# A change to a kernel

A Trainium2 kernel in raw Bass. Each change is traced through the code before it is run; then its result is given, and at the end why.

## The inputs

From the reference program:

~~~python
D_MODEL = 1024
BATCH = 1
SEQ = 512
DEPTH = 1
DEC_BATCH = 1
DEC_SEQ = 64
PAST_LEN = 512
CHUNK = 64
SSM_WIDTH = D_MODEL
SSM_GROUP = 16
SSM_GROUPS = SSM_WIDTH // SSM_GROUP
SSM_STATE = 64
N_HEADS = 16
HEAD_DIM = 64
N_KV_HEADS = 4
Q_PER_KV = N_HEADS // N_KV_HEADS
ATT_WIDTH = N_HEADS * HEAD_DIM
KV_WIDTH = N_KV_HEADS * HEAD_DIM
WINDOW = 128
WIN_CHUNKS = WINDOW // CHUNK
N_MEM = 256
X_HEADS = 4
X_HEAD_DIM = D_MODEL // X_HEADS
X_WIDTH = X_HEADS * X_HEAD_DIM
D_FF = 4 * D_MODEL
EPS = 1e-6
NEG_INF = -1e30
OFF_Q = SSM_WIDTH
OFF_K = OFF_Q + ATT_WIDTH
OFF_V = OFF_K + KV_WIDTH
OFF_GS = OFF_V + KV_WIDTH
OFF_GA = OFF_GS + D_MODEL
IN_WIDTH = OFF_GA + D_MODEL
kernel_name = "hybrid_s5_swa_streaming_step"
~~~

The reference program's inputs, by name, type and shape:

~~~text
x_prompt: float32 [1, 512, 1024]
x_sample: float32 [1, 64, 1024]
mem_prompt: float32 [1, 256, 1024]
cache_win_k: float32 [1, 1, 128, 4, 64]
cache_win_v: float32 [1, 1, 128, 4, 64]
state_ssm_re: float32 [1, 1, 64, 64]
state_ssm_im: float32 [1, 1, 64, 64]
cache_mem_k: float32 [1, 1, 256, 4, 256]
cache_mem_v: float32 [1, 1, 256, 4, 256]
norm_mix_pre: float32 [1, 1024]
norm_mix_post: float32 [1, 1024]
w_in: float32 [1, 1024, 4608]
ssm_a_re: float32 [1, 64, 64]
ssm_a_im: float32 [1, 64, 64]
ssm_log_dt: float32 [1, 64]
ssm_b_re: float32 [1, 64, 64, 16]
ssm_b_im: float32 [1, 64, 64, 16]
ssm_c_re: float32 [1, 64, 16, 64]
ssm_c_im: float32 [1, 64, 16, 64]
ssm_d: float32 [1, 1024]
w_glu: float32 [1, 1024, 1024]
attn_sinks: float32 [1, 16]
p_ssm: float32 [1, 1024, 1024]
p_att: float32 [1, 1024, 1024]
w_out: float32 [1, 1024, 1024]
norm_x_pre: float32 [1, 1024]
norm_x_post: float32 [1, 1024]
norm_mem: float32 [1, 1024]
w_xq: float32 [1, 1024, 1024]
w_xk: float32 [1, 1024, 1024]
w_xv: float32 [1, 1024, 1024]
w_xo: float32 [1, 1024, 1024]
norm_ff_pre: float32 [1, 1024]
norm_ff_post: float32 [1, 1024]
w_ff1: float32 [1, 1024, 4096]
w_ff2: float32 [1, 4096, 1024]
~~~

## The kernel

This version passes the check below. Parts that the changes do not touch are left out, as marked.

~~~python
import math
from contextlib import ExitStack
import concourse.bass as bass
from concourse import mybir
F32 = mybir.dt.float32
F32R = mybir.dt.float32r
I32 = mybir.dt.int32
ACT = mybir.ActivationFunctionType
ALU = mybir.AluOpType
AX = mybir.AxisListType
P = 128
D = 1024
KT = D // P
TP, TS = 512, 64
TT = TP + TS
# ... lines 16 to 20 left out
KV = NKV * HD
PAIRS = 32
SB = 4
NB = TT // SB
NBP = TP // SB
PB = 4
MAGIC = 1.5 * 2.0 ** 23
TWO_PI = 2 * math.pi
C1 = 6.28125
C2 = 0.0019350051879882812
C3 = TWO_PI - C1 - C2
T_Z, T_PATT, T_GLU, T_PSSM, T_WOUT = 0, 36, 44, 52, 60
T_XK, T_XV, T_XQ, T_XO, T_FF = 68, 76, 84, 92, 100
# ... lines 34 to 41 stand in the diff
class Chain:
    def __init__(self, eng, sem):
        self.eng, self.sem, self.base, self.k, self.i, self.per = eng, sem, 0, 0, None, 0
# ... lines 45 to 48 left out
    def enter(self, i, first, per):
        self.base += self.k - first * per
        self.k, self.i, self.per, self.first = 0, i, per, first
    def leave(self, end):
        assert self.k == self.per, (self.k, self.per)
        self.base += end * self.per
        self.k, self.i = 0, None
def build(nc, a):
    ds = bass.ds
    ctx = ExitStack()
    with ctx:
# ... lines 60 to 70 left out
        ident = at(0, "ident", [P, P])
        ones = at(512, "ones", [P, P])
        gains = at(1024, "gains", [P, 64])
        eps = at(1280, "eps", [P, 1])
        halfpi = at(1312, "halfpi", [P, 1])
        sink = at(1344, "sink", [P, 8])
        cidx = at(1376, "cidx", [P, NB])
        cmask = at(1952, "cmask", [P, NB])
        fin = at(2528, "fin", [P, 2, PAIRS, 2])
        init = at(3040, "init", [P, 2, PAIRS])
# ... lines 81 to 96 left out
        sq = at(N0, "sq", [P, 2, TT])
        raw = at(N0 + 2 * TT * 4, "raw", [P, 2, TT])
# ... lines 99 to 110 left out
        def nxt(name, shape, dt=F32):
            n = 4
            for s in shape[1:]:
                n *= s
            r = at(off[0], name, shape, dt)
            off[0] += (n + 31) // 32 * 32
            return r
# ... lines 118 to 139 stand in the diff
        npwi = at(N0 + 4 * TT * 4 + 1024, "npwi", [P, 5, PAIRS])
        thl = at(N0 + 4 * TT * 4 + 1664, "thl", [P, 3, PAIRS])
        earg = raw
# ... lines 143 to 146 left out
        vp = nxt("vp", [P, 9, KV])
        bias = nxt("bias", [P, 8, 192])
# ... lines 149 to 156 left out
        kout = nxt("kout", [P, 2, KV])
        fout = nxt("fout", [PAIRS, 4, P])
# ... lines 159 to 162 left out
        bH = at(S0, "bH", [P, KT, TT], F32R)
        bL = at(S0 + KT * TT * 4, "bL", [P, KT, TT], F32R)
# ... lines 165 to 183 left out
        gp = ctx.enter_context(nc.psum_tensor("gp", [P, 4, 512], F32))
        sp_ = ctx.enter_context(nc.psum_tensor("sp", [P, 4, 512], F32))
        x_copy = nc.dram_tensor("x_scratch", (P, KT * TT), F32).ap()
# ... lines 187 to 192 stand in the diff
        x_spilled = sem("x_spilled")
        x_back = sem("x_back")
        v_read = sem("v_read")
# ... lines 196 to 208 left out
        state_stored = sem("state_stored")
# ... lines 210 to 213 left out
        evac_act = sem("evac_act")
        evac_dve = sem("evac_dve")
        in_h = sem("in_h")
        in_l = sem("in_l")
        raw_ready = sem("raw_ready")
# ... lines 219 to 247 left out
        tab_ps = sem("tab_ps")
        xtab_cp = sem("xtab_cp")
        toep_cp = sem("toep_cp")
# ... lines 251 to 257 stand in the diff
        y_evac = sem("y_evac")
        gelu_done = sem("gelu_done")
        fin_ps = sem("fin_ps")
        fin_cp = sem("fin_cp")
        va_ps = sem("va_ps")
        va_cp = sem("va_cp")
# ... lines 264 to 320 left out
        def _(sp):
# ... lines 322 to 325 left out
            for i, (t0, n) in enumerate(tok):
                src = a["x_prompt"][0, t0:t0 + n, :] if i < 4 else a["x_sample"][0]
# ... lines 328 to 333 left out
            for i, name in enumerate(("ssm_a_re", "ssm_a_im", None, "state_ssm_re", "state_ssm_im")):
                if name:
                    src = a[name][0] if len(a[name].shape) == 3 else a[name][0, 0]
# ... lines 337 to 353 left out
            for t0, name in ((T_PATT, "p_att"), (T_GLU, "w_glu"), (T_PSSM, "p_ssm"), (T_WOUT, "w_out"), (T_XK, "w_xk"),
                             (T_XV, "w_xv"), (T_XQ, "w_xq"), (T_XO, "w_xo")):
                for j in range(8):
                    load_w(t0 + j, j % 2, w_of[name][:, :, j * P:(j + 1) * P])
                    if t0 == T_PATT and j >= 3:
                        load_gate = j - 3
                        if load_gate == 0:
# ... lines 361 to 363 left out
                            sp.wait_ge(y_ps, 8)
# ... lines 365 to 390 left out
            for h in range(2):
# ... lines 392 to 394 left out
                sp.dma_start(a["y_sample"][0][:, c], yst[0:TS, 4, c]).then_inc(stored, 16)
            sp.wait_ge(stored, 16 * 6)
            sp.wait_ge(state_stored, 16 * 8)
            sp.wait_ge(mem_stored, 16 * 2)
        @block.gpsimd
        def _(pool):
# ... lines 401 to 405 left out
            seq(g.tensor_scalar(cmask[:], cidx[:], 1.0, 0.0, ALU.min, ALU.add))
            seq(g.memset(ident[:], 0.0))
            g.affine_select(out=ident[:], in_=ident[:], compare_op=ALU.not_equal, fill=1.0, base=0,
# ... lines 409 to 415 stand in the diff
            def phase_args(m):
                sh = [P, PB, NB]
                th = bk(thl[:, 0, ds(PB * m, PB)], sh)
                tl = bk(thl[:, 1, ds(PB * m, PB)], sh)
                ci = cidx[:].unsqueeze(1).broadcast_to(sh)
                e0 = earg[:, 0].rearrange("p (j c) -> p j c", j=PB)
                e1 = earg[:, 1].rearrange("p (j c) -> p j c", j=PB)
# ... lines 423 to 427 left out
                g.tensor_tensor(e0, e0, e1, ALU.add).then_inc(earg_ready, 1)
            def in_table(m):
                pool.wait_ge(tab_ps, m)
                sh = [P, PB, SB, 16]
                for c, (f0, f1, op) in enumerate(((0, 1, ALU.subtract), (1, 0, ALU.add))):
                    for i, (f, b) in enumerate(((f0, 0), (f1, 1))):
                        fa = fb[:, f, :, ds(PB * m, PB)].rearrange("p s j -> p j s").unsqueeze(3).broadcast_to(sh)
                        ba = btab[:, b, :, ds(PB * m, PB)].rearrange("p k j -> p j k").unsqueeze(2).broadcast_to(sh)
                        last = g.tensor_tensor(prod[:, i, :, 0:SB, :], fa, ba, ALU.mult)
# ... lines 437 to 448 stand in the diff
                    for i, (f, b) in enumerate((f0, f1)):
                        fa = f[:, :, ds(PB * m, PB)].rearrange("p s j -> p j s").unsqueeze(3).broadcast_to(sh)
                        ca = ctab[:, b, ds(PB * m, PB), :].unsqueeze(2).broadcast_to(sh)
                        last = g.tensor_tensor(prod[:, i], fa, ca, ALU.mult)
# ... lines 453 to 458 left out
                last.then_inc(tab_ready, 1)
                pool.wait_ge(tab_ready, m + 1)
# ... lines 461 to 476 stand in the diff
            pool.wait_ge(in_h, KT)
            phase_args(0)
            for m in range(PAIRS // PB):
# ... lines 480 to 487 stand in the diff
                    phase_args(m + 1)
            pool.wait_ge(gemm_done, T_PATT)
            for j in range(2):
                r = slice(64 * j, 64 * j + 64)
# ... lines 492 to 494 left out
            for half in range(2):
                there = slice(64 - 64 * half, 128 - 64 * half)
                g.tensor_copy(kx[64 * half:64 * half + 64], z[there, 16:18, :]).then_inc(kx_ready, 1)
                pool.wait_ge(kx_ready, half + 1)
            pool.wait_ge(va_cp, 6)
            for half in range(2):
                there = slice(64 - 64 * half, 128 - 64 * half)
                g.tensor_copy(ksx[64 * half:64 * half + 64], ks[there]).then_inc(kx_ready, 1)
                pool.wait_ge(kx_ready, half + 3)
            def sum_squares(n):
                for k in range(1, KT):
                    pool.wait_ge(sq_ready, SQUARES[n] + k + 1)
                    g.tensor_tensor(acc[:], acc[:], sq[:, k % 2], ALU.add).then_inc(sq_used, 1)
# ... lines 508 to 511 left out
            for k in range(KT):
                pool.wait_ge(x_part, k + 1)
                g.tensor_tensor(x[:, k, :], x[:, k, :], raw[:, k % 2, :], ALU.add).then_inc(x_done, 1)
# ... lines 515 to 518 left out
        def _(act):
            seq = Chain(act, act_seq)
            s_ = nc.scalar
            def split_h(t, j):
                w, s = j % 2, j % 4
                act.wait_ge(w_loaded[w], 8 * (t - w) + 16)
                if not isinstance(t, int) or t >= 4:
                    act.wait_ge(gemm_done, t - 3)
                s_.activation(wH[s][:], wraw[w][:], ACT.Copy).then_inc(wh_done, 1)
            def result(j):
                return gp[:, 2 * (j % 2):2 * (j % 2) + 2, 0:HT]
# ... lines 530 to 540 left out
            def row_h(i):
                t0, n = tok[i]
# ... lines 543 to 546 left out
                last.then_inc(xh_done, 1) if i < 4 else last.then_inc(in_h, KT)
# ... lines 548 to 550 left out
            s_.activation(gains[:], sp_[:, 3, 0:64], ACT.Copy).then_inc(g_cp, 1)
# ... lines 552 to 559 left out
            def square(n, src, k):
                if k == 0:
                    if n > 1:
                        act.wait_ge(sum_ps, n - 1)
                    s_.activation(acc[:], src, ACT.Square).then_inc(sq_ready, 1)
                else:
                    if k > 2:
                        act.wait_ge(sq_used, ADDS[n] + k - 2)
                    s_.activation(sq[:, k % 2], src, ACT.Square).then_inc(sq_ready, 1)
            def square_for_pe(src, k):
                if k >= 2:
                    act.wait_ge(x4_used, k - 1)
                s_.activation(sq[:, k % 2], src, ACT.Square).then_inc(sq_ready, 1)
# ... lines 573 to 576 left out
            def keep_rstd(n, i):
                act.wait_ge(rstd_ps, n)
                s_.activation(halves(rs[:]), sp_[:, 0:2, 0:HT], ACT.Copy).then_inc(rs_ready, 1)
            def cut_x(gain, k):
                s_.activation(aH[:, k, :], x[:, k, :], ACT.Copy, scale=gains[:, 8 * gain + k:8 * gain + k + 1]).then_inc(in_h, 1)
            n_raw = [0]
            def cut_h(dst, src):
                n_raw[0] += 1
                act.wait_ge(raw_ready, n_raw[0])
                s_.activation(dst, src, ACT.Copy).then_inc(in_h, 1)
            def evac_z(t, j):
                act.wait_ge(gemm_done, t + 1)
                if 8 <= t < 16:
                    q = q4[:, (t - 8) // 2, :, (t % 2) * CH:(t % 2 + 1) * CH]
# ... lines 591 to 596 stand in the diff
                split_h(t + AHEAD, t + AHEAD)
                if t == 0:
                    act.wait_ge(st_ps, 1)
                    s_.activation(dz[:, 0:5, :], sp_[:, 3, 0:160].rearrange("p (i r) -> p i r", i=5), ACT.Copy).then_inc(st_cp, 1)
                if t == 1:
                    act.wait_ge(st_ps, 2)
                    for c in range(2):
                        for q in range(2):
                            src = sp_[0:64, 2 * c + q, :].rearrange("p (r g k) -> p g r k", g=2, k=16)
# ... lines 606 to 610 left out
                if t == 2:
                    act.wait_ge(st_ps, 3)
                    s_.activation(btab[:].rearrange("p c k r -> p c (k r)"), sp_[:, 0:2, :], ACT.Copy).then_inc(st_cp, 1)
# ... lines 614 to 617 left out
                    s_.activation(dz[:, 12], dz[:, 9], ACT.Sin, scale=-0.5, bias=halfpi[:, 0:1]).then_inc(disc_a, 1)
                evac_z(t, t)
                for i in {3: (0, 1), 4: (2, 3), 5: (4,)}.get(t, ()):
                    t0, n = tok[i]
                    for kh in range(2):
                        act.wait_ge(xt_ps, 2 * i + kh + 1)
                        src = sp_[:, (2 * i + kh) % 4, :].rearrange("p (k c) -> p k c", k=4)[:, :, 0:n]
# ... lines 625 to 646 stand in the diff
                    act.wait_ge(gate_stored[j % 2], 8 * (n - j % 2))
# ... lines 648 to 668 stand in the diff
            with nc.allow_non_contiguous_dma(reason="16 sinks, once"):
                for j in range(2):
                    for par in range(2):
                        src = a["attn_sinks"][0].rearrange("(r j p) -> j p r", j=2, p=2)[j, par]
                        act.dma_start(sink[64 * j:64 * j + 64, 4 * par:4 * par + 4],
                                      src.partition_broadcast(64)).then_inc(sink_loaded, 16)
            for i in range(5):
                act.wait_ge(va_ps, i + 1)
                n = 2 if i < 4 else 1
                rows_ = P if i < 4 else TS
                s_.activation(vp[0:rows_, 2 * i:2 * i + n, :],
                              gp[0:rows_, i % 4, 0:n * KV].rearrange("p (i c) -> p i c", i=n), ACT.Copy).then_inc(va_cp, 1)
            act.wait_ge(va_ps, 6)
            s_.activation(kout[:, 0, :], gp[:, 1, 0:KV], ACT.Copy)
            s_.activation(kout[0:TS, 1, :], gp[0:TS, 1, KV:2 * KV], ACT.Copy)
# ... lines 684 to 690 stand in the diff
            act.dma_start(a["win_k_sample"][0, 0, 64:128].rearrange(flat), kout[0:TS, 1, :]).then_inc(state_stored, 16)
            act.dma_start(a["win_v_prompt"][0, 0].rearrange(flat), vp[:, 6, :]).then_inc(state_stored, 16)
            act.dma_start(a["win_v_sample"][0, 0, 64:128].rearrange(flat), vp[0:TS, 8, :]).then_inc(state_stored, 16)
            for i, name in enumerate(("ssm_re_prompt", "ssm_im_prompt", "ssm_re_sample", "ssm_im_sample")):
                act.dma_start(a[name][0, 0].rearrange("(r g) p -> r (g p)", g=2), fout[:, i, :]).then_inc(state_stored, 16)
            def soften(n, b, c0):
                act.wait_ge(m_ready, n + 1)
                for i in range(8):
                    last = s_.activation(sc[b][:, i, c0:192], sc[b][:, i, c0:192], ACT.Exp, bias=negm[:, b, i:i + 1],
                                         accum_out=den[:, b, i:i + 1])
# ... lines 701 to 707 left out
            def band_step(n, b, wide=True, before=True, c0=0):
                for h in range(2):
                    if wide:
                        act.wait_ge(pt_ps, 2 * n + h + 1)
                        s_.activation(pta[b][:, 4 * h:4 * h + 4, :],
                                      sp_[:, 0, :].rearrange("p (i c) -> p i c", i=4), ACT.Copy).then_inc(pta_cp, 1)
                    if h == 0 and before:
                        turned(n - 1)
                if c0 is not None:
                    soften(n + 1, 1 - b, c0)
            soften(0, 0, 128)
            band_step(0, 0, wide=False, before=False, c0=64)
            band_step(1, 1)
            with act.Fori(1, 3) as i:
                for b in range(2):
                    band_step(2 * i + b, b)
# ... lines 724 to 728 left out
            act.wait_ge(state_stored, 16 * 8)
            for k in range(KT):
                s_.activation(aH[:, k, :].rearrange("p (n q) -> p n q", q=CH), att_slab(k), ACT.Copy).then_inc(in_h, 1)
# ... lines 732 to 736 left out
            for j in range(8):
                split_h(T_PATT + j + AHEAD, j + AHEAD)
                if j == 0:
                    gate_sig(0)
                    act.wait_ge(y_evac, 9)
# ... lines 742 to 748 stand in the diff
                split_h(T_GLU + j + AHEAD, j + AHEAD)
                act.wait_ge(gemm_done, T_GLU + j + 1)
                s_.activation(halves(raw[:, j % 2]), result(j), ACT.Sigmoid).then_inc(evac_act, 1)
                cut_h(aH[:, j, :], sq[:, j % 2])
# ... lines 753 to 772 left out
            for j in range(8):
# ... lines 774 to 776 left out
                s_.activation(halves(o[:, j, :]), result(j), ACT.Copy).then_inc(evac_act, 1)
                act.wait_ge(evac_act, ACT_BEFORE[T_WOUT] + j + 1)
# ... lines 779 to 784 left out
            def evac_mem(t, j):
# ... lines 786 to 788 left out
                dst = mkT[:, j, :] if t < T_XV else mvT[:, j % 2, :]
                s_.activation(dst, gp[:, 2 * (j % 2), 0:NMEM], ACT.Copy).then_inc(evac_act, 1)
# ... lines 791 to 802 left out
            for i in range(4):
                act.wait_ge(smk_ps, i + 1)
                s_.activation(smkT[:, 2 * i:2 * i + 2, :],
                              sp_[:, 2 + i % 2, :].rearrange("p (k c) -> p k c", k=2), ACT.Copy).then_inc(smk_cp, 1)
# ... lines 807 to 821 left out
            def cross_out(i):
                t0, n = tok[i]
# ... lines 824 to 878 left out
        def _(dve):
            seq = Chain(dve, dve_seq)
            v = nc.vector
            def split_l(t, j):
                w, s = j % 2, j % 4
                dve.wait_ge(wh_done, t + 1)
                v.tensor_tensor(wL[s][:], wraw[w][:], wH[s][:], ALU.subtract).then_inc(wl_done, 1)
            def result(j):
                return gp[:, 2 * (j % 2):2 * (j % 2) + 2, 0:HT]
# ... lines 888 to 890 left out
            def cut_l(dst, src, h):
                n_in[0] += 1
                dve.wait_ge(in_h, n_in[0])
                v.tensor_tensor(dst, src, h, ALU.subtract).then_inc(in_l, 1)
# ... lines 895 to 904 left out
            def row_l(i):
                t0, n = tok[i]
# ... lines 907 to 967 left out
            for t in range(8):
# ... lines 969 to 1010 left out
                if t == 4:
# ... lines 1012 to 1032 left out
                    tt(d(21), pw[:, 0, 4, :], init[:, 1], ALU.mult)
                    tt(d(22), pw[:, 1, 4, :], init[:, 0], ALU.mult)
                    v.tensor_tensor(a4init[:, 1], d(21), d(22), ALU.add).then_inc(coef_ready, 1)
                    dve.wait_ge(st_ps, 3)
# ... lines 1037 to 1061 stand in the diff
                for i, c in ((0, 0), (2, 1)):
# ... lines 1063 to 1122 stand in the diff
                for j in range(2):
                    head = 4 * (i % 4) + 2 * j + i // 4
                    r = slice(64 * j, 64 * j + 64)
                    last = v.tensor_scalar(bias[r, i, :], dist[r, :], -2.0 ** (-8.0 * (head + 1) / 16), None, ALU.mult)
# ... lines 1127 to 1173 left out
            band_step(8, 0, ahead=False)
            dve.wait_ge(state_stored, 16 * 8)
            for k in range(KT):
# ... lines 1177 to 1183 stand in the diff
            for j in range(8):
# ... lines 1185 to 1191 stand in the diff
                dve.wait_ge(gsig_ready, 8 + j + 1)
                dve.wait_ge(gemm_done, T_PSSM + j + 1)
                v.tensor_tensor(halves(sq[:, j % 2]), result(j), halves(gsig[:, j % 2]), ALU.mult).then_inc(evac_dve, 1)
                dve.wait_ge(evac_dve, 8 + j + 1)
                dve.wait_ge(in_l, n_in[0])
                v.tensor_tensor(raw[:, j % 2], sq[:, j % 2], m1[:, j, :], ALU.add).then_inc(raw_ready, 1)
# ... lines 1198 to 1216 left out
            def kv_out(i):
                dve.wait_ge(kvt_ps, i + 1)
                dst = mk if i < 8 else mv
# ... lines 1220 to 1235 left out
            for j in range(8):
# ... lines 1237 to 1239 left out
                v.tensor_tensor(halves(xq[:, j, :]), result(j), halves(rs[:]), ALU.mult).then_inc(evac_dve, 1)
            def cross_max(i):
# ... lines 1242 to 1247 left out
                ps = gp[0:n, 2 * (i % 2):2 * (i % 2) + 2, :].rearrange("p b (h c) -> p b h c", h=2)
# ... lines 1249 to 1260 left out
            for i in range(5):
# ... lines 1262 to 1265 left out
                t0, n = tok[i]
# ... lines 1267 to 1305 left out
        def _(pe):
            mm = nc.tensor.matmul
            tr = nc.tensor.transpose
# ... lines 1309 to 1352 left out
            def z_slab(t, j, ready=None):
                free = None if isinstance(t, int) and t < 2 else (evac_act, t - 1)
                gemm(t, j, aH, aL, free, ready, ((0, 256), (256, 320)) if isinstance(t, int) and 8 <= t < 16 else ((0, HT), (HT, HT)))
            for t in range(8):
# ... lines 1357 to 1377 left out
                for i in {3: (0, 1), 4: (2, 3), 5: (4,)}.get(t, ()):
# ... lines 1379 to 1381 left out
                    for kh in range(2):
                        if i >= 2:
                            pe.wait_ge(xt_cp, 2 * i + kh - 3)
                        for k in range(4):
# ... lines 1386 to 1433 stand in the diff
                    pe.wait_ge(s_read, n)
                for kv in range(4):
                    for par in range(2):
                        r = slice(64 * par, 64 * par + 64)
# ... lines 1438 to 1441 left out
            def k_keys(n, c0):
                c = slice(CH * n - 2 * CH + c0, CH * n + CH)
# ... lines 1444 to 1462 stand in the diff
                    pe.wait_ge(va_cp, i // 2 - 3)
                n = P if i < 8 else TS
                for h in range(2):
                    last = tr(gp[0:n, (i // 2) % 4, (i % 2) * KV + h * P:(i % 2) * KV + (h + 1) * P],
                              z[:, 18 + h, CH * i:CH * i + n], ident[:])
                if i % 2 or i == 8:
                    last.then_inc(va_ps, 1)
            pe.wait_ge(cache_loaded, 32)
            pe.wait_ge(va_cp, 3)
            for h in range(2):
                tr(gp[:, 1, h * P:(h + 1) * P], z[:, 16 + h, TP - P:TP], ident[:])
                tr(gp[0:TS, 1, KV + h * P:KV + (h + 1) * P], z[:, 16 + h, TP:TT], ident[:])
                last = tr(gp[:, 2, h * P:(h + 1) * P], ck[:, h * P:(h + 1) * P], ident[:])
# ... lines 1476 to 1485 stand in the diff
                if not isinstance(n, int) or n >= 1:
                    pe.wait_ge(att_done, n)
                else:
                    pe.wait_ge(va_cp, 7)
# ... lines 1490 to 1492 left out
            def band_step(n, b, wide, narrow, v_wide, v_narrow, scores):
# ... lines 1494 to 1517 left out
                if narrow:
                    pe.wait_ge(ptb_cp, 2 if isinstance(n, int) and n == 0 else 2 * n)
# ... lines 1520 to 1528 left out
            def v_pair(n):
                return lambda c: vp[:, ds(n, 1), c].rearrange("p o c -> p (o c)")
            def v_one(n):
                return lambda c: vp[0:64, ds(n, 1), c].rearrange("p o c -> p (o c)")
            band_scores(1, 1, 64, k_keys(1, 64))
            pe.wait_ge(y_evac, 9)
            band_step(0, 0, False, True, None, v_one(0), lambda: band_scores(2, 0, 0, k_keys(2, 0)))
            band_step(1, 1, True, False, v_pair(0), None, lambda: band_scores(3, 1, 0, k_keys(3, 0)))
            for n in range(2, 6):
                band_step(n, n % 2, True, True, v_pair(n - 2), v_one(n),
                          lambda: band_scores(n + 2, n % 2, 0, k_keys(n + 2, 0)))
# ... lines 1540 to 1564 left out
            def kv_turn(i):
                pe.wait_ge(evac_act, ACT_BEFORE[T_XK] + i + 1)
                if i >= 2:
                    pe.wait_ge(kvt_cp, i - 1)
                src = mkT[:, i, :] if i < 8 else mvT[:, i % 2, :]
# ... lines 1570 to 1596 left out
            def cross_scores(i):
                t0, n = tok[i]
# ... lines 1599 to 1693 left out
            for k in range(KT):
# ... lines 1695 to 1697 left out
                for i, (t0, n) in enumerate(tok):
                    dst = gp[0:n, 2 * (k % 2) + i // 4, (i % 4) * P:(i % 4 + 1) * P]
# ... lines 1700 to 1726 left out
~~~

## The check

Each version is built for the chip and then run in the instruction-level simulator with its race detector on. The run must end, and the outputs must be finite and agree with the reference within bounds. A version can fail by a data race, a semaphore race, a deadlock, NaN or inf, wrong values, a read of memory that it has not written, or a refusal by the build. The simulator fills memory that was never written with NaN and refuses most reads of bytes that still belong to an earlier tile.

## Change 1, to the kernel above

~~~diff
--- before.py
+++ after.py
@@ -34,8 +34,7 @@
 QUARTERS = 4
 T_END = T_FF + 16 * QUARTERS
 AHEAD = 3
-SSM_SLABS = {m: list(range(12 + 4 * m, 16 + 4 * m)) for m in range(-1, 5)}
-SSM_SLABS[5], SSM_SLABS[6] = [32, 33], [34, 35]
+SSM_SLABS = {m: list(range(12 + 3 * m, 15 + 3 * m)) for m in range(8)}
 G_MIX_PRE, G_MIX_POST, G_X_PRE, G_X_POST, G_MEM, G_FF_PRE, G_FF_POST, G_D = range(8)
 VEC_ROWS = ("norm_mix_pre", "norm_mix_post", "norm_x_pre", "norm_x_post", "norm_mem", "norm_ff_pre", "norm_ff_post",
             "ssm_d")
@@ -118,22 +117,23 @@
         btab = nxt("btab", [P, 2, 16, PAIRS])
         ctab = nxt("ctab", [P, 2, PAIRS, 16])
         pw = nxt("pw", [P, 2, 5, PAIRS])
-        xm = nxt("xm", [P, 2, PB, SB, 32])
+        xm = nxt("xm", [P, 2, SB, PB, 32])
         zm = [nxt("zm0", [P, 2, PB, SB + 1, 32])]
         dz = at(off[0], "dz", [P, 32, PAIRS])
-        xt = nxt("xt", [P, 2, PB, P])
-        toep = [nxt("toep0", [P, PB, P])]
+        xt = nxt("xt", [P, 2, SB, P])
+        toep = [nxt("toep0", [P, P])]
         rho = [nxt("rho0", [P, PB, NB])]
         prod = nxt("prod", [P, 2, PB, SB + 1, 16])
         braw = at(off[0], "braw", [PAIRS, 2, P, 16])
         rot = nxt("rot", [P, 4, PB, NB])
         hs = nxt("hs", [P, 2, PB, NB + 1])
-        ub, er, ei = ([nxt(f"{n}0", [P, PB, NB])] for n in ("ub", "er", "ei"))
+        er, ei = ([nxt(f"{n}0", [P, PB, NB])] for n in ("er", "ei"))
         assert off[0] <= S0 + 52700, off[0] - S0
         off[0] = X0
         zm.append(nxt("zm1", [P, 2, PB, SB + 1, 32]))
-        toep.append(nxt("toep1", [P, PB, P]))
-        for n, l in (("rho", rho), ("ub", ub), ("er", er), ("ei", ei)):
+        zm.append(nxt("zm2", [P, 2, PB, SB + 1, 32]))
+        toep.append(nxt("toep1", [P, P]))
+        for n, l in (("rho", rho), ("er", er), ("ei", ei)):
             l.append(nxt(f"{n}1", [P, PB, NB]))
         assert off[0] <= A0
         fb = at(N0 + 4 * TT * 4, "fb", [P, 2, SB, PAIRS])
@@ -187,6 +187,11 @@
         gates = nc.dram_tensor("gates_scratch", (16, P, TT), F32).ap()
         def att_slab(k):
             return q4[:, k // 2, :, (k % 2) * CH:(k % 2 + 1) * CH]
+        Y0, T0 = 2 * NB, 3 * NB
+        v_slot = [sp_[:, :, c * NB:(c + 1) * NB] for c in range(2)]
+        y_slot = sp_[:, :, Y0:Y0 + NB]
+        def by_time(ap):
+            return ap.rearrange("p (s c) -> p c s", s=SB)
         def sem(name):
             return ctx.enter_context(nc.semaphore(name))
         x_loaded = [sem(f"x_loaded{i}") for i in range(5)]
@@ -251,7 +256,6 @@
         earg_ready = sem("earg_ready")
         trig_ready = sem("trig_ready")
         e_ready = sem("e_ready")
-        u_built = sem("u_built")
         v_ps = sem("v_ps")
         h_ready = sem("h_ready")
         y_ps = sem("y_ps")
@@ -409,7 +413,6 @@
                             pattern=[[-1, P]], channel_multiplier=1).then_inc(const_ready, 1)
             g.memset(xm[:], 0.0)
             g.memset(zm[0][:], 0.0)
-            g.memset(toep[0][:], 0.0)
             seq(g.memset(fin[:], 0.0))
             def bk(ap, shape):
                 return ap.unsqueeze(len(ap.shape)).broadcast_to(shape)
@@ -437,12 +440,12 @@
                     seq(last)
                     for h in range(2):
                         r = slice(64 * h, 64 * h + 64)
-                        seq(g.tensor_tensor(xm[r, c, :, :, 16 * h:16 * h + 16], prod[r, 0, :, 0:SB, :],
+                        seq(g.tensor_tensor(xm[r, c, :, :, 16 * h:16 * h + 16].rearrange("p s j k -> p j s k"), prod[r, 0, :, 0:SB, :],
                                             prod[r, 1, :, 0:SB, :], op))
             def out_table(m):
-                if m >= 2:
-                    pool.wait_ge(y_ps, m - 1)
-                zb = zm[m % 2]
+                if m >= 3:
+                    pool.wait_ge(y_ps, m - 2)
+                zb = zm[m % 3]
                 sh = [P, PB, SB + 1, 16]
                 sets = (((pw[:, 0], 0), (pw[:, 1], 1), ALU.subtract), ((npwi[:], 0), (pw[:, 0], 1), ALU.subtract))
                 for c, (f0, f1, op) in enumerate(sets):
@@ -461,16 +464,10 @@
             def e_table(m):
                 if m >= 2:
                     pool.wait_ge(h_ready, m - 1)
-                eim, erm = ei[m % 2], er[m % 2]
                 pool.wait_ge(trig_ready, m + 1)
                 e0 = earg[:, 0].rearrange("p (j c) -> p j c", j=PB)
                 e1 = earg[:, 1].rearrange("p (j c) -> p j c", j=PB)
-                g.tensor_tensor(eim[:], e0, e1, ALU.mult)
-                seq(g.tensor_tensor(erm[:], e0, e0, ALU.mult))
-                g.tensor_scalar(eim[:], eim[:], 2.0, 0.0, ALU.mult, ALU.add)
-                g.tensor_scalar(erm[:], erm[:], -2.0, 1.0, ALU.mult, ALU.add)
-                g.tensor_tensor(rho[m % 2][:], bk(thl[:, 2, ds(PB * m, PB)], [P, PB, NB]),
-                                cmask[:].unsqueeze(1).broadcast_to([P, PB, NB]), ALU.mult).then_inc(e_ready, 1)
+                g.tensor_tensor(ei[m % 2][:], e0, e1, ALU.mult).then_inc(e_ready, 1)
                 pool.wait_ge(e_ready, m + 1)
             pool.wait_ge(coef_ready, 1)
             pool.wait_ge(st_cp, 3)
@@ -480,8 +477,8 @@
                 in_table(m)
                 if m == 1:
                     pool.wait_ge(x_spilled, 16)
-                    g.memset(toep[1][:], 0.0)
-                    seq(g.memset(zm[1][:], 0.0))
+                    g.memset(zm[1][:], 0.0)
+                    seq(g.memset(zm[2][:], 0.0))
                 out_table(m)
                 e_table(m)
                 if m < 7:
@@ -591,6 +588,9 @@
                     for h, (n0, n) in enumerate(((0, 4), (4, 5))):
                         last = s_.activation(q[:, n0:n0 + n], gp[:, 2 * (j % 2) + h, 0:n * CH].rearrange("p (n q) -> p n q", q=CH), ACT.Copy)
                     last.then_inc(evac_act, 1)
+                elif t < 8:
+                    s_.activation(z[:, t, :].rearrange("p (s h c) -> p h c s", s=SB, h=2),
+                                  result(j).rearrange("p h (c s) -> p h c s", s=SB), ACT.Copy).then_inc(evac_act, 1)
                 else:
                     s_.activation(halves(z[:, t, :]), result(j), ACT.Copy).then_inc(evac_act, 1)
             for t in range(8):
@@ -625,22 +625,21 @@
                         s_.activation(x[:, 4 * kh:4 * kh + 4, t0:t0 + n], src, ACT.Copy).then_inc(xt_cp, 1)
             def trig(m):
                 act.wait_ge(earg_ready, m + 1)
+                if m >= 2:
+                    act.wait_ge(h_ready, m - 1)
+                for j in range(PB):
+                    s_.activation(rho[m % 2][:, j, :], cmask[:], ACT.Copy, scale=thl[:, 2, PB * m + j:PB * m + j + 1])
                 seq(s_.activation(earg[:, 1], earg[:, 0], ACT.Abs))
+                s_.activation(er[m % 2][:].rearrange("p j c -> p (j c)"), earg[:, 1], ACT.Sin, scale=-TWO_PI, bias=halfpi[:, 0:1])
                 s_.activation(earg[:, 1], earg[:, 1], ACT.Sin, scale=-math.pi, bias=halfpi[:, 0:1])
                 s_.activation(earg[:, 0], earg[:, 0], ACT.Sin, scale=math.pi).then_inc(trig_ready, 1)
             trig(0)
-            def u_build(m, b):
-                if not isinstance(m, int) or m >= 1:
-                    act.wait_ge(v_ps, m)
-                act.wait_ge(evac_act, 8)
-                for j in range(PB):
-                    src = z[32 * j:32 * j + 32, ds(m, 1), :].rearrange("p o (c s) -> p (o s) c", s=SB)
-                    for s in range(SB):
-                        last = s_.activation(ub[b][32 * s:32 * s + 32, j, :], src[:, s], ACT.Copy)
-                last.then_inc(u_built, 1)
             def xt_copy(m):
                 act.wait_ge(tab_ps, m + 1)
-                s_.activation(xt[:].rearrange("p c j q -> p c (j q)"), sp_[:, 0:2, :], ACT.Copy).then_inc(xtab_cp, 1)
+                s_.activation(xt[:].rearrange("p c (a s) q -> p (c a) (s q)", a=2), sp_[:, :, 0:2 * P], ACT.Copy).then_inc(xtab_cp, 1)
+                if m >= 2:
+                    act.wait_ge(y_ps, m - 1)
+                s_.activation(toep[m % 2][:].rearrange("p (b c) -> p b c", b=2), sp_[:, 0:2, T0:T0 + 64], ACT.Copy).then_inc(toep_cp, 1)
             def evac_gate(t, j, n):
                 act.wait_ge(gemm_done, t + 1)
                 if not isinstance(n, int) or n >= 2:
@@ -648,21 +647,27 @@
                 s_.activation(halves(sq[:, j % 2]), result(j), ACT.Copy).then_inc(evac_act, 1)
                 act.wait_ge(evac_act, t + 1)
                 act.dma_start(gates[ds(n, 1)].rearrange("o p c -> p (o c)"), sq[:, j % 2]).then_inc(gate_stored[j % 2], 16)
-            def ssm_step(m, slabs, spill):
-                for i, t in enumerate(slabs):
+            def z_out(t):
+                if t < 20:
+                    evac_z(t, t)
+                else:
+                    evac_gate(t, t, t - 20)
+            def ssm_step(m):
+                for i, t in enumerate(SSM_SLABS[m]):
                     split_h(t + AHEAD, t + AHEAD)
-                    if i == 0:
-                        u_build(m + 1, (m + 1) % 2)
-                    if i == len(slabs) - 1 and m < 6:
-                        trig(m + 2)
-                    if spill:
-                        evac_gate(t, t, t - 20)
-                    else:
-                        evac_z(t, t)
-                    if i == len(slabs) // 2 - 1:
+                    z_out(t)
+                    if i == 1 and m < 7:
                         xt_copy(m + 1)
-            for m in range(-1, 7):
-                ssm_step(m, SSM_SLABS[m], m >= 2)
+                if m < 6:
+                    trig(m + 2)
+            for t in range(8, 12):
+                split_h(t + AHEAD, t + AHEAD)
+                z_out(t)
+                if t == 9:
+                    xt_copy(0)
+            trig(1)
+            for m in range(8):
+                ssm_step(m)
             act.wait_ge(tab_ps, 8)
             act.dma_start(cv[:], a["cache_win_v"][0, 0].rearrange("w h d -> w (h d)")).then_inc(cache_loaded, 16)
             act.dma_start(ck[:], a["cache_win_k"][0, 0].rearrange("w h d -> w (h d)")).then_inc(cache_loaded, 16)
@@ -684,7 +689,7 @@
             s_.activation(ks[:, :, 0:128], gp[:, 2, 0:256].rearrange("p (h c) -> p h c", h=2), ACT.Copy)
             s_.activation(ks[:, :, 128:192], z[:, 16:18, TP:TT], ACT.Copy).then_inc(va_cp, 1)
             act.wait_ge(va_ps, 7)
-            s_.activation(fout[:], sp_[0:PAIRS, 3, :].rearrange("p (i c) -> p i c", i=4), ACT.Copy).then_inc(va_cp, 1)
+            s_.activation(fout[:].rearrange("p (b i) c -> p b (i c)", b=2), sp_[0:PAIRS, 0:2, 0:2 * P], ACT.Copy).then_inc(va_cp, 1)
             act.wait_ge(va_cp, 7)
             flat = "w h d -> w (h d)"
             act.dma_start(a["win_k_prompt"][0, 0].rearrange(flat), kout[:, 0, :]).then_inc(state_stored, 16)
@@ -742,7 +747,7 @@
                     for k in range(KT):
                         s_.activation(z[:, k, :], z[:, k, :], ACT.Gelu_apprx_tanh).then_inc(gelu_done, 1)
                     act.wait_ge(gelu_done, 8)
-                s_.activation(bH[:, j, :], z[:, j, :], ACT.Copy).then_inc(in_h, 1)
+                s_.activation(bH[:, j, :].rearrange("p (c s) -> p c s", s=SB), by_time(z[:, j, :]), ACT.Copy).then_inc(in_h, 1)
                 if j:
                     gate_sig(j)
             for j in range(8):
@@ -1037,25 +1042,16 @@
                     v.memset(hs[:, :, :, 0:1], 0.0).then_inc(y_evac, 1)
             def b4(ap, m):
                 return ap[:, ds(PB * m, PB)].unsqueeze(2)
-            def toep_out(m, b):
-                dve.wait_ge(tab_ps, m + 1)
-                ps = sp_[0:32, 2, :].rearrange("p (j c) -> p j c", j=PB)
-                for s in range(SB):
-                    last = v.tensor_copy(toep[b][32 * s:32 * s + 32, :, 32 * s:P], ps[:, :, 0:P - 32 * s])
-                last.then_inc(toep_cp, 1)
-            def turn_in(m, b):
+            def turn_in(m):
                 dve.wait_ge(v_ps, m + 1)
                 dve.wait_ge(e_ready, m + 1)
-                sh = "p j c -> p (j c)"
-                vr = sp_[:, 0:2, 0:2 * NB]
-                vi = sp_[:, 2:4, 0:2 * NB]
-                e_r = er[b][:].rearrange(sh).rearrange("p (b c) -> p b c", b=2)
-                e_i = ei[b][:].rearrange(sh).rearrange("p (b c) -> p b c", b=2)
-                r = [rot[:, i].rearrange(sh).rearrange("p (b c) -> p b c", b=2) for i in range(4)]
+                vr, vi = v_slot
+                e_r, e_i = er[m % 2][:], ei[m % 2][:]
+                r = [rot[:, i] for i in range(4)]
                 v.tensor_tensor(r[0], vr, e_r, ALU.mult)
-                v.tensor_tensor(r[1], vi, e_i, ALU.mult)
+                v.scalar_tensor_tensor(r[1], vi, 2.0, e_i, ALU.mult, ALU.mult)
                 v.tensor_tensor(r[2], vi, e_r, ALU.mult)
-                v.tensor_tensor(r[3], vr, e_i, ALU.mult).then_inc(v_read, 1)
+                v.scalar_tensor_tensor(r[3], vr, 2.0, e_i, ALU.mult, ALU.mult).then_inc(v_read, 1)
                 dve.wait_ge(v_read, m + 1)
                 v.tensor_tensor(r[0], r[0], r[1], ALU.add)
                 seq(v.tensor_tensor(r[2], r[2], r[3], ALU.subtract))
@@ -1063,60 +1059,39 @@
                     w = rot[:, i, :, NBP:NBP + 1]
                     last = v.tensor_tensor(w, w, b4(a4init[:, c], m), ALU.add)
                 seq(last)
-            def scan_and_turn(m, b):
+            def scan_and_turn(m):
+                b = m % 2
                 sh = "p j c -> p (j c)"
                 v.tensor_tensor_scan(rot[:, 1].rearrange(sh), rho[b][:].rearrange(sh), rot[:, 0].rearrange(sh), 0.0,
                                      ALU.mult, ALU.add)
                 seq(v.tensor_tensor_scan(rot[:, 3].rearrange(sh), rho[b][:].rearrange(sh), rot[:, 2].rearrange(sh), 0.0,
                                          ALU.mult, ALU.add))
                 v.tensor_tensor(rot[:, 0], rot[:, 1], er[b][:], ALU.mult)
-                seq(v.tensor_tensor(rot[:, 2], rot[:, 3], ei[b][:], ALU.mult))
+                seq(v.scalar_tensor_tensor(rot[:, 2], rot[:, 3], 2.0, ei[b][:], ALU.mult, ALU.mult))
+                if m:
+                    y_out(m - 1)
                 v.tensor_tensor(hs[:, 0, :, 1:NB + 1], rot[:, 0], rot[:, 2], ALU.subtract)
-                v.tensor_tensor(rot[:, 1], rot[:, 1], ei[b][:], ALU.mult)
+                v.scalar_tensor_tensor(rot[:, 1], rot[:, 1], 2.0, ei[b][:], ALU.mult, ALU.mult)
                 seq(v.tensor_tensor(rot[:, 3], rot[:, 3], er[b][:], ALU.mult))
                 seq(v.tensor_tensor(hs[:, 1, :, 1:NB + 1], rot[:, 1], rot[:, 3], ALU.add))
-                v.tensor_copy(fin[:, :, ds(PB * m, PB), 0:1], hs[:, :, :, NBP:NBP + 1])
-                seq(v.tensor_copy(fin[:, :, ds(PB * m, PB), 1:2], hs[:, :, :, NB:NB + 1]))
-                v.tensor_copy(hs[:, :, :, NBP:NBP + 1], init[:, :, ds(PB * m, PB)].unsqueeze(3)).then_inc(h_ready, 1)
+                v.tensor_copy(fin[:, :, PB * m:PB * m + PB, 0:1], hs[:, :, :, NBP:NBP + 1])
+                seq(v.tensor_copy(fin[:, :, PB * m:PB * m + PB, 1:2], hs[:, :, :, NB:NB + 1]))
+                v.tensor_copy(hs[:, :, :, NBP:NBP + 1], init[:, :, PB * m:PB * m + PB].unsqueeze(3)).then_inc(h_ready, 1)
             def y_out(m):
                 dve.wait_ge(y_ps, m + 1)
-                for j in range(PB):
-                    r = slice(32 * j, 32 * j + 32)
-                    zu = z[r, ds(m, 1), :].rearrange("p o (c s) -> p (o s) c", s=SB)
-                    for s in range(SB):
-                        last = v.scalar_tensor_tensor(zu[:, s], zu[:, s], gains[r, ds(8 * G_D + m, 1)],
-                                                      sp_[32 * s:32 * s + 32, j // 2, (j % 2) * NB:(j % 2 + 1) * NB],
-                                                      ALU.mult, ALU.add)
-                last.then_inc(y_evac, 1)
-            def ssm_step(m, b, slabs):
-                short = len(slabs) == 2
-                for j in range(4):
-                    if not short:
-                        split_l(slabs[j] + AHEAD, j + AHEAD)
-                    elif j >= 2:
-                        split_l(slabs[j - 2] + AHEAD, slabs[j - 2] + AHEAD)
-                    if j == 0:
-                        turn_in(m, b)
-                    if j == 1:
-                        scan_and_turn(m, b)
-                    if j == 2:
-                        toep_out(m + 1, 1 - b)
-                    if j == 3:
-                        y_out(m)
+                u = z[:, m, :].rearrange("p (s c) -> p s c", s=SB)
+                v.scalar_tensor_tensor(u, u, gains[:, 8 * G_D + m:8 * G_D + m + 1], y_slot, ALU.mult, ALU.add).then_inc(y_evac, 1)
+            def ssm_step(m):
+                t0 = SSM_SLABS[m][0] + AHEAD
+                turn_in(m)
+                split_l(t0, t0)
+                scan_and_turn(m)
+                split_l(t0 + 1, t0 + 1)
+                split_l(t0 + 2, t0 + 2)
             for t in range(8, 12):
                 split_l(t + AHEAD, t + AHEAD)
-                if t == 10:
-                    toep_out(0, 0)
-            with dve.Fori(0, 2) as i:
-                seq.enter(i, 0, 2 * 7)
-                for b in range(2):
-                    m = 2 * i + b
-                    ssm_step(m, b, [12 + 4 * m + j for j in range(4)])
-            seq.leave(2)
-            for m in range(4, 7):
-                ssm_step(m, m % 2, SSM_SLABS[m])
-            turn_in(7, 1)
-            scan_and_turn(7, 1)
+            for m in range(8):
+                ssm_step(m)
             dve.wait_ge(dist_ready, 1)
             seq(v.scalar_tensor_tensor(dist[:], dist[:], -1.0, dist[:], ALU.mult, ALU.max))
             for i in range(8):
@@ -1177,7 +1152,8 @@
                 cut_l(aL[:, k, :].rearrange("p (n q) -> p n q", q=CH), att_slab(k), aH[:, k, :].rearrange("p (n q) -> p n q", q=CH))
             for j in range(8):
                 split_l(T_PATT + j + AHEAD, j + AHEAD)
-                cut_l(bL[:, j, :], z[:, j, :], bH[:, j, :])
+                natural = "p (c s) -> p c s"
+                cut_l(bL[:, j, :].rearrange(natural, s=SB), by_time(z[:, j, :]), bH[:, j, :].rearrange(natural, s=SB))
                 dve.wait_ge(gsig_ready, j + 1)
                 dve.wait_ge(gemm_done, T_PATT + j + 1)
                 v.tensor_tensor(halves(m1[:, j, :]), result(j), halves(gsig[:, j % 2]), ALU.mult).then_inc(evac_dve, 1)
@@ -1185,7 +1161,8 @@
                 split_l(T_GLU + j + AHEAD, j + AHEAD)
                 dve.wait_ge(evac_act, ACT_BEFORE[T_GLU] + j + 1)
                 dve.wait_ge(in_l, n_in[0])
-                v.tensor_tensor(sq[:, j % 2], raw[:, j % 2], z[:, j, :], ALU.mult).then_inc(raw_ready, 1)
+                v.tensor_tensor(sq[:, j % 2].rearrange(natural, s=SB), raw[:, j % 2].rearrange(natural, s=SB), by_time(z[:, j, :]),
+                                ALU.mult).then_inc(raw_ready, 1)
                 cut_l(aL[:, j, :], sq[:, j % 2], aH[:, j, :])
             for j in range(8):
                 split_l(T_PSSM + j + AHEAD, j + AHEAD)
@@ -1386,48 +1363,61 @@
                             c = (4 * kh + k) * P
                             last = tr(sp_[:, (2 * i + kh) % 4, k * P:k * P + n], xin[0:n, i, c:c + P], ident[0:n, 0:n])
                         last.then_inc(xt_ps, 1)
-            def table(m, b, first=False):
+            def table(m):
                 pe.wait_ge(tab_ready, m + 1)
-                if first:
+                if m == 0:
                     pe.wait_ge(xt_cp, 10)
                 else:
                     pe.wait_ge(v_read, m)
+                    pe.wait_ge(toep_cp, m)
+                    pe.wait_ge(y_evac, m)
                 for c in range(2):
-                    for j in range(PB):
-                        tr(sp_[:, c, j * P:(j + 1) * P], xm[:, c, j].rearrange("p s k -> p (s k)"), ident[:])
-                for j in range(PB):
+                    for q in range(SB):
+                        i = SB * c + q
+                        tr(sp_[:, i // 2, (i % 2) * P:(i % 2 + 1) * P], xm[:, c, q].rearrange("p j k -> p (j k)"), ident[:])
+                for h in range(2):
                     for c in range(2):
-                        last = mm(sp_[0:32, 2, j * P:(j + 1) * P], xm[:, c, j, SB - 1, :],
-                                  zm[b][:, c, j, 0:SB, :].rearrange("p s k -> p (s k)"), start=(c == 0), stop=(c == 1))
+                        for j in range(PB):
+                            last = mm(sp_[32 * j:32 * j + 32, h, T0:T0 + 64], xm[:, c, SB - 1, j, :],
+                                      zm[m % 3][:, c, j, 2 * h:2 * h + 2, :].rearrange("p s k -> p (s k)"),
+                                      start=(c == 0), stop=(c == 1), tile_position=(0, 32 * j))
                 last.then_inc(tab_ps, 1)
-            def inputs(m, b):
+            def inputs(m):
                 pe.wait_ge(xtab_cp, m + 1)
                 pe.wait_ge(toep_cp, m + 1)
-                pe.wait_ge(u_built, m + 1)
-                for c in (1, 0):
-                    if c == 0:
-                        pe.wait_ge(y_evac, m + 1)
-                    for j in range(PB):
-                        last = mm(sp_[:, 2 * c + j // 2, (j % 2) * NB:(j % 2 + 1) * NB], xt[:, c, j, :], ub[b][:, j, :],
-                                  start=True, stop=True)
+                pe.wait_ge(evac_act, 8)
+                for c in range(2):
+                    for q in range(SB):
+                        for j in range(PB):
+                            r = slice(32 * j, 32 * j + 32)
+                            last = mm(sp_[:, j, c * NB:(c + 1) * NB], xt[r, c, q, :], z[r, m, q * NB:(q + 1) * NB],
+                                      start=(q == 0), stop=(q == SB - 1), tile_position=(32 * j, 0))
                 last.then_inc(v_ps, 1)
-            def outputs(m, b, last_one=False):
+            def outputs(m):
                 pe.wait_ge(h_ready, m + 1)
-                if not last_one:
-                    pe.wait_ge(xtab_cp, m + 2)
-                for j in range(PB):
-                    dst = sp_[:, j // 2, (j % 2) * NB:(j % 2 + 1) * NB]
+                if m < 7:
+                    pe.wait_ge(v_read, m + 2)
+                pe.wait_ge(y_evac, m + 1)
+                def y(q, j):
+                    return sp_[32 * j:32 * j + 32, q, Y0:Y0 + NB]
+                for q in range(SB):
                     for c in range(2):
-                        mm(dst, zm[b][:, c, j, 1:SB + 1, :].rearrange("p s k -> p (s k)"), hs[:, c, j, 0:NB],
-                           start=(c == 0), stop=False)
-                    last = mm(dst, toep[b][:, j, :], ub[b][:, j, :], start=False, stop=True)
+                        for j in range(PB):
+                            mm(y(q, j), zm[m % 3][:, c, j, q + 1, :], hs[:, c, j, 0:NB], start=(c == 0), stop=False,
+                               tile_position=(0, 32 * j))
+                for q in range(SB):
+                    for n in range(q + 1):
+                        for j in range(PB):
+                            r = slice(32 * j, 32 * j + 32)
+                            last = mm(y(q, j), toep[m % 2][r, 32 * n:32 * n + 32], z[r, m, (q - n) * NB:(q - n + 1) * NB],
+                                      start=False, stop=(n == q), tile_position=(32 * j, 32 * j))
                 last.then_inc(y_ps, 1)
             z_slab(8, 0)
             z_slab(9, 1)
-            table(0, 0, first=True)
+            table(0)
             z_slab(10, 2)
             z_slab(11, 3)
-            inputs(0, 0)
+            inputs(0)
             def band_scores(n, b, c0, keys):
                 pe.wait_ge(kx_ready, 4 if n == 8 else 2)
                 if n >= 1:
@@ -1444,19 +1434,19 @@
                 return lambda kv, par: (z[:, 16 + kv // 2, c] if kv % 2 == par else kx[:, kv // 2, c])
             def sample_keys(kv, par):
                 return (ks if kv % 2 == par else ksx)[:, kv // 2, :]
-            def ssm_step(m, b, slabs):
-                half = len(slabs) // 2
-                j0 = slabs[0] if isinstance(slabs[0], int) else 0
-                for j in range(half):
-                    z_slab(slabs[j], j0 + j)
-                table(m + 1, 1 - b)
-                z_slab(slabs[half], j0 + half)
-                outputs(m, b)
-                if half == 2:
-                    z_slab(slabs[3], 3)
-                inputs(m + 1, 1 - b)
-            for m in range(7):
-                ssm_step(m, m % 2, SSM_SLABS[m])
+            def ssm_step(m):
+                a, b, c = SSM_SLABS[m]
+                z_slab(a, a)
+                if m:
+                    outputs(m - 1)
+                z_slab(b, b)
+                if m < 7:
+                    table(m + 1)
+                z_slab(c, c)
+                if m < 7:
+                    inputs(m + 1)
+            for m in range(8):
+                ssm_step(m)
             pe.wait_ge(evac_act, T_PATT)
             for i in range(9):
                 if i % 2 == 0 and i >= 8:
@@ -1476,10 +1466,10 @@
             last.then_inc(va_ps, 1)
             pe.wait_ge(va_cp, 6)
             band_scores(0, 0, 128, k_keys(0, 128))
-            outputs(7, 1, last_one=True)
+            outputs(7)
             for w in range(2):
                 for c in range(2):
-                    last = tr(sp_[0:PAIRS, 3, (2 * w + c) * P:(2 * w + c + 1) * P], fin[:, c, :, w], ident[:])
+                    last = tr(sp_[0:PAIRS, w, c * P:(c + 1) * P], fin[:, c, :, w], ident[:])
             last.then_inc(va_ps, 1)
             def turn_out(n, b):
                 pe.wait_ge(o_cp, n + 1)
~~~

### Trace

1. Hunks in order.
- `SSM_SLABS`: slabs 12+3m..14+3m, m=0..7.
- SBUF: `xm`, `xt` reordered; `toep` becomes [P,P]; `ub` removed; `zm2` added.
- New `Y0`=288, `T0`=432, `v_slot`, `y_slot` on the four banks of `sp_`; `by_time`.
- `u_built` removed; `toep` memsets removed; `xm` write rearranged.
- Pool `out_table`: `zm[m%3]`, wait `y_ps>=m-2`. `e_table` writes only `ei`. `zm[2]` memset.
- ACT: `evac_z` for t<8 permutes `z`; `trig` writes `rho`, `er`; `xt_copy` copies four banks and `toep`; new step order; `fout` source; `bH` via `by_time`.
- DVE: `turn_in`, `scan_and_turn`, `y_out` rewritten, loop unrolled; later `z` reads via `by_time`.
- PE: `table`, `inputs`, `outputs`, step order, `fin` transposes.

2. Space and shapes. NB=144. X0 area before: zm1 5120 B, toep1 2048, four tiles of 2304 = 16384. After: 10240+512+6912 = 17664, a growth of 1280 B; `A0` is left out. PSUM columns: V 0:288, y 288:432, toep 432:496, all inside 512. The `evac_z` view gives time = 288h+4c+s, stored at s*144+72h+c, which equals `by_time` with c'=72h+c, if HT=288. That agrees.

3. PE order: table(0), inputs(0), then slab, table(1), slab, inputs(1), then per step m: slab a, outputs(m-1), slab b, table(m+1), slab c, inputs(m+1). `y_evac` starts at 1 from the `hs` memset, and y_out(k) raises it to k+2. y_out(7) is not in the printed loop; the later `y_evac>=9` waits show it sits in left-out lines.

4. Does it deadlock? table(m+1) needs `v_read>=m+1` (turn_in(m)), `toep_cp>=m+1`, and `y_evac>=m+1`, which is y_out(m-1). That call lies in scan_and_turn(m) and waits `y_ps>=m`, from outputs(m-1), which PE issues earlier. outputs(m-1) needs `h_ready>=m`, `v_read>=m+1` and `y_evac>=m`, all from DVE work before that y_out. turn_in(m) needs `e_ready>=m+1`, so trig(m), placed on ACT at the end of step m-2. trig(m) waits `h_ready>=m-1`: scan(m-2) needs y_ps from outputs(m-3), issued in PE step m-2 after slab a. Slab a+1 of step m needs split_l of tile 13+3m, done in DVE step m-1. DVE step m runs split_l(15+3m) after turn_in(m); ACT's split_h(15+3m) needs `gemm_done>=12+3m`, slabs through step m-1. xt_copy(m+1) waits `tab_ps>=m+2` after z_out(b); slab c needs `evac_act>=c-1`, the evacuation of slab a, and its weights came from DVE step m-1. For m=0 those are tiles 11..14 from the preceding loop. No cycle appears.

5. Pool: in_table(m) waits `tab_ps>=m`; out_table(m) waits `y_ps>=m-2`, outputs(m-3), the last reader of `zm[m%3]`. For m=7 that is outputs(4), issued in PE step 5, ahead of table(7) in step 6. The memset of `zm[2]` is completed by `seq` before out_table(1). e_table(m) waits `h_ready>=m-1` for the `ei` reuse, and phase_args(m+1) follows `e_ready>=m+1`. `er` and `rho` on ACT get the same `h_ready` wait and reach DVE through `trig_ready`, then `e_ready`. Closed.

6. Same-engine neighbours in `trig`. After `seq(Abs)`, the `er` activation reads `earg[:,1]` and the next activation overwrites it in place with no wait. The old `trig` had no such pair, since `seq` ordered Abs before its writers. The old DVE code has a matching pattern: `rot[:,1]` is read at `rot[:,0] = rot[:,1]*er`, but a `seq` follows before the overwrite. `hs[:,0]` reads `rot[:,0]`, `rot[:,2]`, not overwritten next. So this read-then-write on ACT stands unguarded. The Trainium skill, "PSUM — Partial Sum Buffer", states that the ScalarE queue is strict FIFO, while by its ScalarE page back-to-back activations overlap. Whether a later write trailing an earlier read counts as a race, the Trainium skill does not say. A possible fault.

7. PSUM banks between engines. The same PSUM page states that two engines in one bank and quadrant collide even on disjoint columns, so each phase needs ordering. Sequence: inputs(m) [PE], turn_in(m) [DVE], outputs(m-1) [PE, waits `v_read>=m+1`], y_out(m-1) [DVE], table(m+1) [PE, waits `y_evac>=m+1`], xt_copy(m+1) [ACT], inputs(m+1) [PE, waits both copy semaphores]. For m=0, table(1) waits `v_read>=1`. The chain is fully serial. The tail: outputs(7), then the `fin` transposes into banks 0 and 1, columns 0:256, directly after `y_ps` becomes 8. y_out(7) on DVE then reads `y_slot`, columns 288:432 of banks 0..3, all partitions, waiting only on `y_ps>=8`. The transposes write partitions 0:32 of banks 0 and 1 with no printed wait on `y_evac>=9`, and ACT's `fout` copy reads those banks after `va_ps>=7`, also unordered with y_out(7). The old code kept the transposes in bank 3 and y in banks 0 and 1. Now no bank is free of y. If y_out(7) comes soon after `y_ps>=8`, nothing printed orders it against the transposes or the `fout` read. Its exact position is left out; it must come before PE's `y_evac>=9` wait, and a wait on `va_cp>=7` before it is not shown. Also `band_scores(0,...)` precedes outputs(7); its bank is left out.

8. Row tiles in one bank. In `inputs`, row tile j writes bank j, which is legal. In `outputs`, the second loop uses `tile_position=(32*j, 32*j)` with j innermost, so four row tiles write bank q back to back, in different quadrants. The PSUM page quotes the vendor: different row tiles cannot access the same bank at once, and software must synchronise them. The measured error was for one bank and quadrant. y(q,j) is also written first by a full-row matmul and then by a row-tile one. No semaphore separates them, so this is a second bank conflict, met at outputs(0).

9. Written-bits. `inputs`: c=0 group finishes before the c=1 start in the same bank. `table`: each toep group (h,j) has its own bank and quadrant, started after the transposes. `outputs`: each (q,j) has its own bank and quadrant. Values hold.

10. `toep[m%2]` reuse waits `y_ps>=m-1`, outputs(m-2). `xt` overwrite follows `tab_ps>=m+1`, issued after inputs(m-1); matmuls complete in order. All 128 columns of `toep` are written, so the removed memsets are harmless. y_out(m-1) precedes the `hs` overwrite and gives it the `y_ps>=m` wait; y_out writes `z[:,m-1]` after outputs read it.

11. Trigonometry: er = sin(π/2 − 2π|e|) = cos(2πe), with the argument in [−π/2, π/2] if |e|≤0.5; ei lacks the factor 2, restored in all four DVE uses.

12. Weighing. No deadlock and no value error was found. Three conflicts remain: row tiles sharing a bank in outputs(0), the unguarded ACT pair, and the tail, where the moved `fin` transposes and `fout` copy share banks 0 and 1 with y_out(7) with no printed ordering. The tail is the firmest. The forecast is a data race through a PSUM bank conflict.

Verdict before the run: it fails with a data race (chance of passing: 33 in 100).

### Result

The version failed with a data race.

~~~text
PsumBankConflict: PSUM bank conflict (core 0): DVE READ(sp) and the earlier PE WRITE(sp) both use PSUM bank 4, partitions 0-31, and nothing orders them: the earlier instruction is PE instruction #2920 and engine DVE is only synchronized with PE instructions through #2918.
Prior Instruction I-7215 :  PE Matmult out=[dt.float32@sp_set+128:[[2048, 32], [1, 128]]] in=[dt.float32@ident_set:[[128, 128], [1, 128]], dt.float32@fin_set+64:[[128, 128], [2, 32]]] start_tensor_calc=True stop_tensor_calc=True is_transpose=True tile_size=(128, 32) tile_position=(0, 0) 
Current Instruction I-3116 : DVE TensorScalarPtr wait:S[y_ps]>=8 out=[dt.float32@z_set+4032:[[11520, 128], [1, 576]]] in=[dt.float32@z_set+4032:[[11520, 128], [1, 576]], dt.float32@gains_set+63:[[64, 128], [1, 1]], dt.float32@sp_set+288:[[2048, 128], [512, 4], [1, 144]]] op0=AluOpType.mult reverse0=False op1=AluOpType.add reverse1=False apply_transpose=False is_tensor_scalar_addr=False is_scalar_tensor_tensor=True is_tensor_tensor_scan=False negate_second_output=False  update:S[y_evac]++1
~~~

## Trying a fix

Step 7 found this tail conflict: I-7215 is the `fin` transpose with w=0, c=1; I-3116 is `y_out(7)`, synchronized only through #2918. PE needs `y_evac>=9` before transposing. The moved staging likewise needs `va_cp>=7` before attention's writes to bank 0 of `sp_`.

~~~diff
--- before.py
+++ after.py
@@ -1468,4 +1468,5 @@
             band_scores(0, 0, 128, k_keys(0, 128))
             outputs(7)
+            pe.wait_ge(y_evac, 9)
             for w in range(2):
                 for c in range(2):
@@ -1522,5 +1523,5 @@
                 return lambda c: vp[0:64, ds(n, 1), c].rearrange("p o c -> p (o c)")
             band_scores(1, 1, 64, k_keys(1, 64))
-            pe.wait_ge(y_evac, 9)
+            pe.wait_ge(va_cp, 7)
             band_step(0, 0, False, True, None, v_one(0), lambda: band_scores(2, 0, 0, k_keys(2, 0)))
             band_step(1, 1, True, False, v_pair(0), None, lambda: band_scores(3, 1, 0, k_keys(3, 0)))
~~~

The memset and eight `y_out` calls give nine increments, so the transposes and, through `va_ps`, the `fout` copy follow the last read of y. The message shows `y_out(7)` depending on no PE instruction after #2918, so waiting there should not deadlock. The second wait needs only ACT's copy after `va_ps>=7`, and keeps the later band steps behind it. The left-out attention lines, and values never yet compared, are the remaining risk; passing is likely. Chance of passing: 83 in 100.

The patched version passed the check.

The run confirms the first wait: the transposes and the `fout` copy now follow `y_out(7)`, and no deadlock appeared. This cures the fault, though the patched version was not run on a chip. `band_scores(1, ...)` can no longer overlap `y_out(7)`. No run tested the second wait alone; that it "needs" adding is a guess at left-out lines: `turn_out(0)` already waits for `va_cp>=7`, and neither its call nor the first attention write to bank 0 or 1 of `sp_` is printed.

## Why change 1 failed

The deciding rule is from the Trainium skill, "PSUM — Partial Sum Buffer": two engines in one bank and quadrant collide whatever the columns. In the passing kernel the `fin` transposes wrote bank 3 and `y_out` read banks 0 and 1, so no wait between them was needed.

By that page a chip would be harmed when the accesses overlap: status 1004 and wrong reads (not run). The repair touches neither the row tiles in `outputs` nor the `trig` pair; their chip behaviour is unsettled.

The trace in hindsight. Step 7 decided it, although the position of `y_out(7)` was left out.

Step 8 is false for the check: "a second bank conflict, met at outputs(0)". The failing run got past `outputs(7)` with no report of those matmuls, and the patched version, which keeps them, passed; the four diagonal tiles write four different quadrants. The full-row matmul and the row-tile one of `y(q, j)` do share a bank and quadrant, and the check reported nothing for them either. The chip question is open for the four diagonal tiles, not run.

Step 3 says "then slab, table(1)"; two slabs, 12 and 13, come between `inputs(0)` and `table(1)`.

The doubt of step 6 is settled for the checker only for this pair in this kernel: the patched version keeps the pair and passed. So of the three conflicts in step 12 only the tail was reported.

Step 2 assumed HT=288 and lacked `A0`; step 3 inferred `y_out(7)`, which the message confirms; step 11 assumed |e|≤0.5.

To carry over. When a change spreads a PSUM result over more banks or moves another user into those banks, list every access by another engine per bank and quadrant, the tail after the loop included, and find the wait that orders each pair; disjoint columns do not separate them.
